# A change to a kernel

A Trainium2 kernel in raw Bass. Each change is traced through the code before it is run; then its result is given, and at the end why.

## The inputs

From the reference program:

~~~python
D_MODEL = 1024
BATCH = 1
SEQ = 256
DEPTH = 2
MEM_LEN = 256
N_BRANCHES = 4
MIX_WIDTH = D_MODEL // N_BRANCHES
HEAD_DIM = 64
MIX_HEADS = MIX_WIDTH // HEAD_DIM
NSA_CMP_LEN = 32
NSA_CMP_STRIDE = 16
NSA_SLC_LEN = 64
NSA_TOP_N = 8
NSA_WINDOW = 512
Q_BLOCK = 128
FORCE_BONUS = 1e4
N_BUCKETS = 32
MAX_DISTANCE = 128
RET_CHUNK = 128
ROPE_BASE = 10000.0
RET_NORM_EPS = 1e-5
RWKV_DECAY_LORA = 32
RWKV_AAA_LORA = 32
RWKV_GATE_LORA = 64
RWKV_GN_EPS = 64e-5
RWKV_SIZES = (MIX_WIDTH, MIX_WIDTH, MIX_WIDTH, RWKV_DECAY_LORA, RWKV_AAA_LORA, RWKV_GATE_LORA)
RWKV_COLS = sum(RWKV_SIZES)
CONV_WIDTH = 3
XA_HEADS = 4
XA_HEAD_DIM = D_MODEL // XA_HEADS
D_FF = 4 * D_MODEL
IN_SIZES = (MIX_WIDTH, 6 * HEAD_DIM, 3 * MIX_HEADS, 4 * MIX_WIDTH, RWKV_COLS, 3 * MIX_WIDTH, N_BRANCHES * D_MODEL)
IN_COLS = sum(IN_SIZES)
RMS_EPS = 1e-6
NEG_INF = -1e30
N_EVEN = (DEPTH + 1) // 2
N_ODD = DEPTH // 2
EPS = 1e-6
LRU_WIDTH = D_MODEL // 2
LRU_BLOCKS = 8
CONV_W = 4
LRU_C = 8.0
def setup_inputs(seed=0):
    out = dict(first_inputs(seed))
    for name, value in second_inputs(seed + 1).items():
        if name != "x":
            out[name + "_2"] = value
    return out
def setup_inputs(seed=0):
    import zlib
    import numpy as np
    out = dict(_drawn_inputs(seed))
    spreads = {}
    factors = {'nsa_cmp_pe': 5.785,
     'ret_norm_g': 5.321,
     'rwkv_w2': 3.366,
     'rwkv_a0': 2.883,
     'rwkv_k_k': 5.744,
     'rwkv_k_a': 4.569,
     'rwkv_ln_g': 5.78,
     'rwkv_ln_b': 6.197,
     'ln_xa_pre': 2.961,
     'ln_xa_post': 2.781,
     'ln_mlp_pre': 3.108,
     'ln_mlp_post': 3.304,
     'norm_mix_2': 6.098,
     'norm_ffn_2': 5.494,
     'norm_final_2': 8.184,
     'ev_conv_b_2': 6.596,
     'ev_ga_w_2': 3.684,
     'ev_ga_b_2': 27.174,
     'ev_gx_b_2': 8.0,
     'ev_f_b_2': 62.812,
     'od_gate_b_2': 8.0,
     'od_head_norm_2': 25.347}
    for name, (base, spread) in spreads.items():
        noise = np.random.default_rng([zlib.crc32(name.encode()), seed]).standard_normal(out[name].shape)
        drawn = base * np.exp(spread * noise) if base else spread * noise
        out[name] = jnp.asarray(drawn.astype(out[name].dtype))
    for name, factor in factors.items():
        out[name] = (out[name] * factor).astype(out[name].dtype)
    return out
~~~

## The kernel

This version passes the check below. Parts that the changes do not touch are left out, as marked.

~~~python
import math
from contextlib import ExitStack
import numpy as np
import concourse.bass as bass
from concourse import mybir
F32 = mybir.dt.float32
U32 = mybir.dt.uint32
I32 = mybir.dt.int32
ALU = mybir.AluOpType
ACT = mybir.ActivationFunctionType
AX = mybir.AxisListType.X
P = 128
D = 1024
T = 256
# ... lines 15 to 31 left out
NEXP = 8
BIG, SMALL = 128, 64
PAIRS = NEXP // 2
STEP = 256
UPS = FFE // STEP
# ... lines 37 to 177 left out
        self.sem = ctx.enter_context(nc.semaphore(name))
# ... lines 179 to 185 left out
def build(nc, a, out):
# ... lines 187 to 193 left out
    def sem(name):
        return count_of(name).sem
    def value(s, count):
        return count if loop.reg is None else loop.reg * s.per_round + count
    def up(name, by=1):
        s = count_of(name)
        s.posted += by
        if loop.reg is not None:
            loop.touched[(s, "")] = s.per_round
        return by
    def at(name):
        return value(count_of(name), count_of(name).posted)
    def due(who, name, by=1):
        s = count_of(name)
        s.taken[who] = s.taken.get(who, 0) + by
        if loop.reg is not None:
            loop.touched[(s, who)] = s.per_round
        return value(s, s.taken[who])
# ... lines 212 to 229 left out
    with ctx:
# ... lines 231 to 244 left out
        ps = ctx.enter_context(nc.psum_tensor("ps", [P, 8, 512], F32))
# ... lines 246 to 286 left out
        def hidden_b(g):
# ... lines 288 to 306 left out
        def extras(g):
            return (5, 6, 8, 9, 10) if g < (PAIRS - 1) * UPS else (5, 6)
# ... lines 309 to 312 left out
        def slots_a(p):
# ... lines 314 to 316 left out
        pick_gate = U(7, size=768).rearrange("p (s t c) -> p s t c", s=3, t=NT)
        spread = U(9, size=768).rearrange("p (s t) -> p s t", s=3)
# ... lines 319 to 362 left out
        def up_bank(i, w, part, steps):
            return 2 * w + part if i == steps - 1 else 0
# ... lines 365 to 422 left out
        for name, by in (("up_a_full0", 16 * UPS // 2), ("up_a_full1", 16 * UPS // 2), ("up_b_full0", 16 * UPS),
                         ("down_a_full0", 16 * UPS // 2), ("down_a_full1", 16 * UPS // 2), ("down_b_full0", 16 * UPS),
                         ("up_a", UPS), ("up_b", UPS), ("down_a", UPS), ("down_b", UPS), ("hidden_psum", 4 * UPS), ("hidden_act", 4 * UPS),
                         ("hidden_ready", 4 * UPS), ("gate_order", 4 * UPS)):
# ... lines 427 to 429 left out
        def _(sp):
# ... lines 431 to 480 left out
            def id_of(g, side):
                r = g // UPS + PAIRS * side
# ... lines 483 to 485 left out
            def up_slab(g, side):
                if g < PAIRS * UPS:
                    up_rings[side].load(sp, [(whole, a["od_exp_w13"][bass.ds(id_of(g, side), 1), g % UPS, :, :].rearrange("e p n -> p (e n)"))])
            def down_slab(g, side):
                if g < PAIRS * UPS:
                    down_rings[side].load(sp, [(whole, a["od_exp_w2_2"][bass.ds(id_of(g, side), 1), g % UPS, :, :].rearrange("e p n -> p (e n)"))])
# ... lines 492 to 495 left out
            for g in range(PAIRS * UPS):
# ... lines 497 to 548 left out
        def _(pe):
            mm = nc.tensor.matmul
            def tr(o, i, n):
                return nc.tensor.transpose(o, i, ident[0:n, 0:n])
# ... lines 553 to 566 left out
            def seven(w, tokens, ws, ts_, turned=False):
# ... lines 568 to 573 left out
                for part in (factors[0:4], factors[4:7]):
# ... lines 575 to 580 left out
                    for c, (lhs, rhs) in enumerate(part):
                        if c == 2 and len(part) == 4:
# ... lines 583 to 593 left out
            def norm_T(src, ts=range(NT)):
                for t in ts:
                    pe.wait_ge(sem("norm_rows"), due("pe", "norm_rows"))
                    for half in range(2):
                        b = 4 + 2 * t + half
                        for j in range(4):
                            k = 4 * half + j
                            last = tr(ps[:, b, j * P:(j + 1) * P], src[:, t, k * P:(k + 1) * P], P)
# ... lines 602 to 624 left out
            def softmax_turn(n_keys):
# ... lines 626 to 629 left out
                for h in range(4):
                    for s in range(n_st):
                        last = tr(banks(6, 2, w)[:, (h * n_st + s) * P:(h * n_st + s + 1) * P],
# ... lines 633 to 705 left out
            def retention():
# ... lines 707 to 711 left out
                for t in range(NT):
                    pe.wait_ge(sem("ret_in_sbuf"), due("pe", "ret_in_sbuf"))
                    for c in range(4):
                        last = tr(ps[:, 4 + t, c * P:(c + 1) * P], rot[:, t, c * P:(c + 1) * P], P)
# ... lines 716 to 736 left out
                for t in range(NT):
                    for k in range(2):
                        last = tr(ps[:, 5, k * T + t * P:k * T + (t + 1) * P], orow[:, t, k * P:(k + 1) * P], P)
                last.then_inc(sem("ret_in_psum"), up("ret_in_psum"))
            def rwkv(l):
# ... lines 742 to 757 left out
                for i, src in ((0, rw_B), (1, rw_K)):
                    for hp in range(2):
                        tr(ps[:, 4, (2 * i + hp) * P:(2 * i + hp + 1) * P], src[:, hp, 0:P], P)
                for n in range(NT):
                    for hp in range(2):
                        tr(ps[:, 5, (2 * n + hp) * P:(2 * n + hp + 1) * P], rw_v[:, hp, n * P:(n + 1) * P], P)
# ... lines 764 to 785 left out
                for half in range(2):
                    for q, c in of_four(half):
                        last = tr(ps[:, 6 + half, c], rw_XT[:, q, :], P)
# ... lines 789 to 846 left out
            def rwkv_outputs():
                y = U(2, size=512).rearrange("p (n x) -> p n x", n=NT)
                pe.wait_ge(sem("rwkv_out_rows"), due("pe", "rwkv_out_rows"))
                for n in range(NT):
                    for r in range(2):
                        last = tr(ps[:, 4, r * T + n * P:r * T + (n + 1) * P], y[:, n, r * P:(r + 1) * P], P)
# ... lines 853 to 927 left out
            def cross():
# ... lines 929 to 955 left out
                for t in range(NT):
                    pe.wait_ge(sem("weights_ready"), due("pe", "weights_ready"))
                    for q in range(8):
                        last = tr(banks(4 + 2 * t, 2)[:, q * P:(q + 1) * P], cross_S(t)[:, q * P:(q + 1) * P], P)
# ... lines 960 to 974 left out
            def ffn(steps, gated, edges):
# ... lines 976 to 986 left out
                def up_products(i, w, s, part):
# ... lines 988 to 993 left out
                    bank = up_bank(i, w, part, steps)
                    if bank > 1:
                        pe.wait_ge(sem("sums_ready"), due("pe", "sums_ready"))
                    elif (i, w, part) != (begun, 0, 0):
                        pe.wait_ge(sem("products_out"), due("pe", "products_out"))
                    for c, (lhs, rhs) in enumerate(factors[4 * part:4 * part + 4]):
                        if c == 2 and part == 0:
# ... lines 1001 to 1061 left out
                for w in range(1 + gated):
                    for part in range(2):
                        up_products(i, w, s, part)
# ... lines 1065 to 1070 left out
                pe.wait_ge(sem("products_out"), due("pe", "products_out", 2 * (1 + gated)))
# ... lines 1072 to 1077 left out
            def dense_pair():
                for n in range(2 * UPS + 1):
                    if n < 2 * UPS:
# ... lines 1081 to 1098 left out
                    if n < 2 * UPS:
# ... lines 1100 to 1151 left out
            def fox_turn(g):
                t, hg = fox_groups[g]
                pe.wait_ge(sem("weights_ready"), due("pe", "weights_ready"))
                for i in range(4):
                    for s2 in range(t + 1):
                        c = 512 * (g == 1) + ((t + 1) * i + s2) * P
                        last = tr(banks(6, 2)[:, c:c + P], fox_S(g)[:, i, s2 * P:(s2 + 1) * P], P)
# ... lines 1159 to 1224 left out
            for h in range(H):
                last = tr(ps[:, 3, h * P:(h + 1) * P], gla_kst[:, h, :], P)
# ... lines 1227 to 1236 left out
            rows_inputs(4)
            def head(h):
                return slice(h * T, (h + 1) * T)
            pe.wait_ge(sem("gla_v"), due("pe", "gla_v"))
            pe.wait_ge(sem("gla_in_sbuf"), due("pe", "gla_in_sbuf"))
            for h in range(H):
                last = mm(banks(6, 2)[:, head(h)], gla_rows[:, h, :], gla_v[:, 0, head(h)], start=True, stop=True)
            last.then_inc(sem("gla_in_psum"), up("gla_in_psum"))
            pe.wait_ge(sem("gla_in_sbuf"), due("pe", "gla_in_sbuf"))
            for h in range(H):
                last = mm(banks(4, 2)[:, head(h)], gla_sc[:, 2 * h, :], gla_v[:, 0, head(h)], start=True, stop=True)
            last.then_inc(sem("gla_out"), up("gla_out"))
            rows_inputs(5)
            pe.wait_ge(sem("gla_in_sbuf"), due("pe", "gla_in_sbuf"))
            for h in range(H):
                mm(banks(6, 2)[:, head(h)], gla_sc[:, 2 * h + 1, :], gla_v[:, 1, head(h)], start=True, stop=False)
                last = mm(banks(6, 2)[:, head(h)], gla_qst[:, h, :], gla_state[:, h, :], start=False, stop=True)
            last.then_inc(sem("gla_out"), up("gla_out"))
            rows_inputs(6)
            rows_inputs(7)
            def gla_turn(n):
                pe.wait_ge(sem("gla_in_sbuf"), due("pe", "gla_in_sbuf"))
                for k in range(KD):
                    last = tr(banks(4 + 2 * n, 2)[:, k * P:(k + 1) * P], gla_o[:, n, k * P:(k + 1) * P], P)
                last.then_inc(sem("gla_in_psum"), up("gla_in_psum"))
            def gla_turned(n):
                pe.wait_ge(sem("gla_in_sbuf"), due("pe", "gla_in_sbuf"))
            rows_out(merged, "sum_psum", then_T=hrows, turn=gla_turn, turned=gla_turned)
            for t in range(NT):
                take_hT(2)
                for k in range(KD):
                    last = mm(ps[:, 0, t * NEXP:(t + 1) * NEXP], hT[:, k, t * P:(t + 1) * P], routw[:, k, :], start=(k == 0), stop=(k == KD - 1))
                if t == 0:
                    norm_T(hrows, [1])
            last.then_inc(sem("router_psum"), up("router_psum"))
            before, all_ = cst[:, C_BEFORE:C_BEFORE + P], cst[:, C_ONES:C_ONES + P]
            pe.wait_ge(sem("chosen"), due("pe", "chosen"))
            mm(ps[:, 3, 0:8], all_, chosen[:, 0, :], start=True, stop=False)
            mm(ps[:, 3, 0:8], all_, chosen[:, 1, :], start=False, stop=True).then_inc(sem("slots_psum"), up("slots_psum"))
            mm(ps[:, 2, 0:8], before, chosen[:, 0, :], start=True, stop=True)
            mm(ps[:, 2, 8:16], before, chosen[:, 1, :], start=True, stop=False)
            mm(ps[:, 2, 8:16], all_, chosen[:, 0, :], start=False, stop=True).then_inc(sem("slots_psum"), up("slots_psum"))
            def up_a(g, part):
                if part == 0:
                    side["up_a"] = up_rings[0].take(pe).rearrange("p (w h k n) -> p w h k n", w=2, h=2, k=4)
                w, xs, ts_ = side["up_a"], slots_a(g // UPS).rearrange("p (h k) c -> p h k c", h=2), slot_sums(g // UPS)
                first, second = slice(0, SMALL), slice(SMALL, BIG)
# ... lines 1284 to 1291 stand in the diff
                    for k in range(4):
                        for z in range(2):
                            last = mm(ps[SMALL * z:SMALL * (z + 1), 0, c * P:(c + 1) * P], lhs[:, k, :], rhs[:, k, z * P:(z + 1) * P], start=(k == 0), stop=(k == 3))
                done = "up_a" if part else "up_products"
                last.then_inc(sem(done), up(done))
            def up_b(g):
                s, xs = up_rings[1].take(pe), slots_b(g // UPS)
                v = s.rearrange("p (w k n) -> p k w n", w=2, k=KD)
                for k in range(KD):
                    for j in range(2):
                        last = mm(ps[SMALL * j:SMALL * (j + 1), 1, 0:2 * P].rearrange("p (w n) -> p w n", w=2), xs[:, k, :], v[:, k, :, j * P:(j + 1) * P],
                                  start=(k == 0), stop=(k == KD - 1))
                last.then_inc(sem("up_b"), up("up_b"))
            def down_a(g):
                w2 = down_rings[0].take(pe).rearrange("p (j z b n) -> p j b z n", j=2, z=2, b=2)
                he, hs, ws = hidden_a(g), hidden_a_sums(g), down_a_sums
                pe.wait_ge(sem("sums_ready"), due("pe", "sums_ready", 2))
                if g and g % UPS == 0:
                    pe.wait_ge(sem("pair_summed"), due("pe", "pair_summed", 2))
                for c, (lhs, rhs) in enumerate(((he[:, 0, 0, :], w2[:, 0, 0]), (he[:, 0, 1, :], w2[:, 1, 0]), (hs[:, 3, :], w2[:, 1, 1]), (he[:, 1, 1, :], ws[:, 3]),
                                                (hs[:, 0, :], ws[:, 0]), (hs[:, 1, :], ws[:, 1]), (hs[:, 2, :], ws[:, 2]))):
                    for z in range(2):
                        last = mm(gathered_a(c)[SMALL * z:SMALL * (z + 1), :], lhs, rhs[:, z, :],
# ... lines 1315 to 1320 stand in the diff
                pe.wait_ge(sem("rows_b"), due("pe", "rows_b"))
# ... lines 1322 to 1328 stand in the diff
                        last = mm(ps[SMALL * half:SMALL * (half + 1), 6, :], he[:, j, :], w2[:, j, half * 512:(half + 1) * 512],
                                  start=(g % UPS == 0 and j == 0), stop=(g % UPS == UPS - 1 and j == 1))
                last.then_inc(sem("down_b"), up("down_b"))
            def gather_a(p, ks, bank):
                for k in ks:
                    for t in range(NT):
                        last = mm(ps[:, bank + k // 4, k % 4 * BIG:(k % 4 + 1) * BIG], hrows[:, t, k * P:(k + 1) * P], pick(p)[:, 0, t, :],
                                  start=(t == 0), stop=(t == NT - 1))
                last.then_inc(sem("slots_a_psum"), up("slots_a_psum"))
            def gather_b(p, b):
                for k in range(KD):
                    for t in range(NT):
                        last = mm(ps[:, b, k * SMALL:(k + 1) * SMALL], hrows[:, t, k * P:(k + 1) * P], pick(p)[:, 1, t, 0:SMALL],
                                  start=(t == 0), stop=(t == NT - 1))
                last.then_inc(sem("slots_a_psum"), up("slots_a_psum"))
            def turn_spread(parts):
# ... lines 1345 to 1356 stand in the diff
                    turn_spread((2,))
                if p < PAIRS - 1:
# ... lines 1359 to 1367 stand in the diff
                    last = mm(ps[:, bank + 2 * t + z, :], spread[r, s, t * P:(t + 1) * P], y_a[r, s].rearrange("p b n -> p (b n)"), start=start, stop=False, skip_group_check=True)
                return last
            def spread_b(bank, t, start):
                for half in range(2):
                    r = slice(SMALL * half, SMALL * (half + 1))
                    last = mm(ps[:, bank + 2 * t + half, :], spread[r, 2, t * P:(t + 1) * P], y_b[r, :], start=start, stop=False, skip_group_check=True)
                return last
            def scatter():
                pe.wait_ge(sem("y_a"), due("pe", "y_a", 2))
                for t in (1, 0):
                    for s in range(2):
                        spread_a(2, t, s, s == 0)
                pe.wait_ge(sem("y_b"), due("pe", "y_b"))
                for t in (1, 0):
                    spread_b(2, t, False).then_inc(sem("pair_sums"), up("pair_sums"))
            def last_scatter():
                pe.wait_ge(sem("y_b"), due("pe", "y_b"))
                spread_b(4, 1, True)
                pe.wait_ge(sem("y_a"), due("pe", "y_a"))
                spread_a(4, 1, 0, False)
                pe.wait_ge(sem("y_a"), due("pe", "y_a"))
                spread_a(4, 1, 1, False).then_inc(sem("sum_psum"), up("sum_psum"))
                spread_b(4, 0, True)
                spread_a(4, 0, 0, False)
                spread_a(4, 0, 1, False).then_inc(sem("sum_psum"), up("sum_psum"))
            pe.wait_ge(sem("most_known"), due("pe", "most_known"))
            fullest = pe.value_load(most_int, min_val=0, max_val=4096)
            before_branch, slabs_before = counts_now(), [r.taken for r in up_rings + down_rings]
            with pe.If(fullest <= 8 * BIG):
                pe.wait_ge(sem("picked"), due("pe", "picked", 2 * NT))
                gather_a(0, range(KD), 5)
                gather_b(0, 7)
                for g in range(PAIRS * UPS):
                    p, i = divmod(g, UPS)
                    if g == 0:
                        pe.wait_ge(sem("slots_a"), due("pe", "slots_a", 2))
                        up_b(g)
                    up_a(g, 0)
                    if g:
                        turn(g - 1)
                    if p and i == 1:
# ... lines 1409 to 1416 stand in the diff
                turn(PAIRS * UPS - 1)
                down_b(PAIRS * UPS - 1)
                down_a(PAIRS * UPS - 1)
                last_scatter()
            go_back(before_branch)
            for r, n in zip(up_rings + down_rings, slabs_before):
                r.taken = n
            with pe.Else():
                seed()
                pe.wait_ge(sem("ranked"), due("pe", "ranked"))
                for t in range(NT):
                    last = tr(ps[0:NEXP, 1, t * P:(t + 1) * P], gates_r[:, t, :], P)
                last.then_inc(sem("router_T_psum"), up("router_T_psum"))
                gatesT = U(4, off=64, size=T, parts=NEXP)
                pe.wait_ge(sem("router_T"), due("pe", "router_T"))
                for e in range(NEXP):
                    last = mm(ps[:, e // 2, (e % 2) * T:(e % 2 + 1) * T], sel[:, e, :], gatesT, start=True, stop=True)
                last.then_inc(sem("router_rows_psum"), up("router_rows_psum"))
                pe.wait_ge(sem("router_rows"), due("pe", "router_rows"))
                with pe.Fori(0, PAIRS) as p:
                    enter(p)
                    dense_pair()
                    leave(PAIRS)
                close("sum_psum")
        @block.scalar
        def _(act):
            def A(o, i, f=ACT.Copy, **kw):
                nc.scalar.activation(o, i, f, **kw).then_inc(sem("act_order"), up("act_order"))
                act.wait_ge(sem("act_order"), at("act_order"))
            def take():
                act.wait_ge(sem("proj_ready"), due("act", "proj_ready"))
                b = proj["act"] % PROJ
                proj["act"] += 1
                return ps[:, b, :]
            def side_gates(n):
                for u in range(gated["act"], gated["act"] + n):
                    act.wait_ge(sem("side_psum"), due("act", "side_psum"))
                    if u >= 2:
                        act.wait_ge(sem("side_summed"), due("act", "side_summed"))
                    half = gainrow[:, u % 2 * 512:(u % 2 + 1) * 512]
                    A(half[:, 0:T], ps[:, u % PROJ, 0:T], ACT.Sigmoid)
                    nc.scalar.activation(half[:, T:2 * T], ps[:, u % PROJ, T:2 * T], ACT.Copy).then_inc(sem("side_gate"), up("side_gate"))
                    act.wait_ge(sem("side_gate"), at("side_gate"))
                gated["act"] += n
                if gated["act"] == 4 * KD:
                    act.wait_ge(sem("side_summed"), due("act", "side_summed", 2))
                    gated["act"] = 0
# ... lines 1464 to 1498 left out
            def ffn_products(steps, gated):
# ... lines 1500 to 1505 left out
                for i in range(plain_steps(gated), steps):
                    for w in range(1 + gated):
                        p = products_in(i, w, gated)
                        for part, c in enumerate((slice(0, 4), slice(4, 7))):
                            act.wait_ge(sem("up_products"), due("act", "up_products"))
                            nc.scalar.activation(p[:, c, :], ps[:, up_bank(i, w, part, steps), 0:(c.stop - c.start) * P].rearrange("p (c t) -> p c t", t=P), ACT.Copy).then_inc(sem("products_out"), up("products_out"))
                            act.wait_ge(sem("products_out"), at("products_out"))
                            if w and part == 0:
# ... lines 1514 to 1517 left out
                    if i == steps - 2:
                        act.wait_ge(sem("slabB_used"), accumulated)
                        nc.scalar.activation(U(12, size=512), ps[:, 1, :], ACT.Copy).then_inc(sem("products_out"), up("products_out"))
                        act.wait_ge(sem("products_out"), at("products_out"))
# ... lines 1522 to 1758 left out
            with act.If(fullest <= 8 * BIG):
                for g in range(PAIRS * UPS):
                    act.wait_ge(sem("up_products"), due("act", "up_products"))
                    nc.scalar.activation(products_a[:, 0:4, :], ps[:, 0, 0:4 * P].rearrange("p (c n) -> p c n", n=P), ACT.Copy).then_inc(sem("products_out"), up("products_out"))
                    act.wait_ge(sem("products_out"), at("products_out"))
# ... lines 1764 to 1767 left out
                    nc.scalar.activation(products_a[:, 4:7, :], ps[:, 0, 0:3 * P].rearrange("p (c n) -> p c n", n=P), ACT.Copy).then_inc(sem("products_out"), up("products_out"))
                    act.wait_ge(sem("products_out"), at("products_out"))
# ... lines 1770 to 1773 left out
            with act.Else():
                with act.Fori(0, PAIRS) as p:
                    enter(p)
                    ffn(2 * UPS, True)
                    leave(PAIRS)
            after("sum_psum", False, (1, 0))
        @block.vector
        def _(dve):
# ... lines 1782 to 1911 left out
            def ffn_products(steps, gated):
# ... lines 1913 to 1941 left out
                def combine(i, w, d, done="dve_order"):
                    p = products_in(i, w, gated)
                    both = U(2, off=512, size=2 * P).rearrange("p (c t) -> p c t", c=2)
                    dve.wait_ge(sem("products_out"), due("dve", "products_out", 2))
# ... lines 1946 to 1962 left out
                def first_tokens():
                    dve.wait_ge(sem("slabB_used"), accumulated)
                    dve.wait_ge(sem("products_out"), due("dve", "products_out"))
# ... lines 1966 to 2470 left out
            stt(most, by_size[0:1, PAIRS:PAIRS + 1], float(BIG // SMALL), by_size[0:1, 0:1], ALU.mult, ALU.max)
# ... lines 2472 to 2482 left out
            def pick_a(p):
                for t in range(NT):
                    v.tensor_scalar(pick(p)[:, 0, t, :], slots_iota, slot_r[:, t, p:p + 1], chosen_r[:, t, p:p + 1], ALU.is_equal, ALU.mult).then_inc(sem("picked"), up("picked"))
                    dve.wait_ge(sem("picked"), at("picked"))
            def pick_b(p):
                r = PAIRS + p
                for t in range(NT):
                    v.tensor_scalar(pick(p)[:, 1, t, 0:SMALL], slots_iota[:, 0:SMALL], slot_r[:, t, r:r + 1], chosen_r[:, t, r:r + 1], ALU.is_equal, ALU.mult).then_inc(sem("picked"), up("picked"))
                    dve.wait_ge(sem("picked"), at("picked"))
            pick_a(0)
            pick_b(0)
            dve.wait_ge(sem("router_exp"), due("dve", "router_exp"))
            ts(stat[:, 44:46], stat[:, 40:42], 1.0, None, ALU.add)
            V(v.reciprocal(stat[:, 44:46], stat[:, 44:46]))
            mul(stat[:, 46:48], stat[:, 44:46], stat[:, 40:42])
            for t in range(NT):
                ts(lg[:, t, :], iota, idxf[:, t, 0:1], stat[:, 44 + t:45 + t], ALU.is_equal, ALU.mult)
                ts(gates[:, t, :], iota, idxf[:, t, 1:2], stat[:, 46 + t:47 + t], ALU.is_equal, ALU.mult)
                add(gates[:, t, :], gates[:, t, :], lg[:, t, :])
            in_order_of_rank(4, 6).then_inc(sem("ranked"), up("ranked"))
            dve.wait_ge(sem("ranked"), at("ranked"))
            fullest = dve.value_load(most_int, min_val=0, max_val=4096)
            before_branch = counts_now()
            with dve.If(fullest <= 8 * BIG):
                twice = cst[:, C_IOTA:C_IOTA + SMALL].unsqueeze(1).broadcast_to([P, 2, SMALL])
                gain = gT["norm_ffn_2"][:, 1, :].unsqueeze(2)
                def gate_a(p, s):
                    iotas = cst[:, C_IOTA + SMALL * s:C_IOTA + SMALL * (s + 1)].unsqueeze(1).broadcast_to([P, 2, SMALL])
                    for t in range(NT):
                        v.tensor_scalar(pick_gate[:, s, t, :].rearrange("p (d c) -> p d c", d=2), iotas, slot_r[:, t, p:p + 1], gates_r[:, t, p:p + 1], ALU.is_equal, ALU.mult).then_inc(sem("pick_gates"), up("pick_gates"))
                        dve.wait_ge(sem("pick_gates"), at("pick_gates"))
                def gate_b(p):
                    r = PAIRS + p
                    for t in range(NT):
                        v.tensor_scalar(pick_gate[:, 2, t, :].rearrange("p (d c) -> p d c", d=2), twice, slot_r[:, t, r:r + 1], gates_r[:, t, r:r + 1], ALU.is_equal, ALU.mult).then_inc(sem("pick_gates"), up("pick_gates"))
                        dve.wait_ge(sem("pick_gates"), at("pick_gates"))
                def then(ins):
                    ins.then_inc(sem("gate_order"), up("gate_order"))
                    dve.wait_ge(sem("gate_order"), at("gate_order"))
                def take_slots_a(p, ks, bank):
                    dve.wait_ge(sem("slots_a_psum"), due("dve", "slots_a_psum"))
                    n = len(ks)
                    v.tensor_tensor(slots_a(p)[:, ks[0]:ks[0] + n, :], banks(bank, n // 4).rearrange("p (k c) -> p k c", k=n), gain[:, ks[0]:ks[0] + n, :].broadcast_to([P, n, BIG]), ALU.mult).then_inc(sem("slots_a"), up("slots_a"))
                    dve.wait_ge(sem("slots_a"), at("slots_a"))
                def take_slots_b(p, b):
                    dve.wait_ge(sem("slots_a_psum"), due("dve", "slots_a_psum"))
                    v.tensor_tensor(slots_b(p), ps[:, b, :].rearrange("p (k c) -> p k c", k=KD), gain.broadcast_to([P, KD, SMALL]), ALU.mult).then_inc(sem("slots_a"), up("slots_a"))
# ... lines 2530 to 2536 stand in the diff
                    b11, b12, b21, b22 = xs[:, 0, :, 0:SMALL], xs[:, 0, :, SMALL:BIG], xs[:, 1, :, 0:SMALL], xs[:, 1, :, SMALL:BIG]
                    then(v.tensor_tensor(d[:, 0], b12, b11, ALU.subtract))
                    then(v.tensor_tensor(d[:, 1], b22, d[:, 0], ALU.subtract))
                    then(v.tensor_tensor(d[:, 2], b22, b12, ALU.subtract))
                    then(v.tensor_tensor(d[:, 3], b21, d[:, 1], ALU.subtract))
                def up_slab_of(g):
                    dve.wait_ge(sem(f"up_a_full{g % 2}"), 16 * (g // 2 + 1))
                    w = up_rings[0].bufs[g % 2].rearrange("p (w h k n) -> p w h k n", w=2, h=2, k=4)
                    return w[:, 0, 0], w[:, 0, 1], w[:, 1, 0], w[:, 1, 1]
                def first_up_sums(g):
                    a11, a12, a21, a22 = up_slab_of(g)
                    then(v.tensor_tensor(up_a_sums(0), a21, a22, ALU.add))
                    then(v.tensor_tensor(up_a_sums(1), up_a_sums(0), a11, ALU.subtract))
                def second_up_sums(g):
                    a11, a12, a21, a22 = up_slab_of(g)
                    then(v.tensor_tensor(up_a_sums(2), a11, a21, ALU.subtract))
                    v.tensor_tensor(up_a_sums(3), a12, up_a_sums(1), ALU.subtract).then_inc(sem("sums_ready"), up("sums_ready"))
                    dve.wait_ge(sem("sums_ready"), at("sums_ready"))
                def down_sums_of(g):
                    dve.wait_ge(sem(f"down_a_full{g % 2}"), 16 * (g // 2 + 1))
                    w2, ws = down_rings[0].bufs[g % 2].rearrange("p (j z b n) -> p j b z n", j=2, z=2, b=2), down_a_sums
                    then(v.tensor_tensor(ws[:, 0], w2[:, 0, 1], w2[:, 0, 0], ALU.subtract))
                    then(v.tensor_tensor(ws[:, 1], w2[:, 1, 1], ws[:, 0], ALU.subtract))
                    then(v.tensor_tensor(ws[:, 2], w2[:, 1, 1], w2[:, 0, 1], ALU.subtract))
                    v.tensor_tensor(ws[:, 3], w2[:, 1, 0], ws[:, 1], ALU.subtract).then_inc(sem("sums_ready"), up("sums_ready"))
                    dve.wait_ge(sem("sums_ready"), at("sums_ready"))
                def turned(g, b_first):
                    dve.wait_ge(sem("turned_b"), due("dve", "turned_b"))
                    if not b_first:
                        then(v.tensor_copy(hidden_a(g).rearrange("p s j c -> p (s j c)"), ps[:, 7, 0:2 * P]))
                    v.tensor_copy(hidden_b(g), ps[:, 7, 2 * P:3 * P]).then_inc(sem("hidden_b"), up("hidden_b"))
                    dve.wait_ge(sem("hidden_b"), at("hidden_b"))
                    if b_first:
                        then(v.tensor_copy(hidden_a(g).rearrange("p s j c -> p (s j c)"), ps[:, 7, 0:2 * P]))
                    he, hs = hidden_a(g), hidden_a_sums(g)
                    then(v.tensor_tensor(hs[:, 0, :], he[:, 1, 0, :], he[:, 1, 1, :], ALU.add))
                    then(v.tensor_tensor(hs[:, 1, :], hs[:, 0, :], he[:, 0, 0, :], ALU.subtract))
                    then(v.tensor_tensor(hs[:, 2, :], he[:, 0, 0, :], he[:, 1, 0, :], ALU.subtract))
                    v.tensor_tensor(hs[:, 3, :], he[:, 0, 1, :], hs[:, 1, :], ALU.subtract).then_inc(sem("sums_ready"), up("sums_ready"))
                    dve.wait_ge(sem("sums_ready"), at("sums_ready"))
                def join_up():
                    p, d = products_a, joined_a
                    then(v.tensor_tensor(d[:, 0:4:3, :], p[:, 1:4:2, :], p[:, 0:1, :].broadcast_to([P, 2, P]), ALU.add))
                    then(v.tensor_tensor(both_a, p[:, 2:5:2, :], d[:, 3:4, :].broadcast_to([P, 2, P]), ALU.add))
                    then(v.tensor_tensor(d[:, 1:3, :], both_a, p[:, 5:7, :], ALU.add))
                    v.tensor_tensor(d[:, 3, :], both_a[:, 1, :], p[:, 2, :], ALU.add).then_inc(sem("gate_sums"), up("gate_sums"))
                    dve.wait_ge(sem("gate_sums"), at("gate_sums"))
                def take_y_a():
                    then(v.tensor_copy(y_1, gathered_a(0)))
                    then(v.tensor_tensor(y_a[:, 0, 0, :], gathered_a(1), y_1, ALU.add))
                    then(v.tensor_tensor(y_2, gathered_a(5), y_1, ALU.add))
                    then(v.tensor_tensor(y_1, gathered_a(4), y_2, ALU.add))
                    v.tensor_tensor(y_a[:, 0, 1, :], gathered_a(2), y_1, ALU.add).then_inc(sem("y_a"), up("y_a"))
                    dve.wait_ge(sem("y_a"), at("y_a"))
                    then(v.tensor_tensor(y_3, gathered_a(6), y_2, ALU.add))
                    then(v.tensor_tensor(y_a[:, 1, 0, :], gathered_a(3), y_3, ALU.add))
                    v.tensor_tensor(y_a[:, 1, 1, :], gathered_a(4), y_3, ALU.add).then_inc(sem("y_a"), up("y_a"))
                    dve.wait_ge(sem("y_a"), at("y_a"))
                def take_y_b():
                    dve.wait_ge(sem("down_b"), due("dve", "down_b", UPS))
                    v.tensor_copy(y_b, ps[:, 6, :]).then_inc(sem("y_b"), up("y_b"))
                    dve.wait_ge(sem("y_b"), at("y_b"))
                take_slots_a(0, range(KD), 5)
                first_up_sums(0)
                take_slots_b(0, 7)
                sums_of_slots(0)
                second_up_sums(0)
                for g in range(PAIRS * UPS):
                    p, i = divmod(g, UPS)
                    if g > 1:
                        dve.wait_ge(sem("down_a"), due("dve", "down_a"))
                    if p and i == 1:
                        take_y_a()
                        take_y_b()
                    if g:
                        down_sums_of(g - 1)
                        turned(g - 1, False)
                    if p and i == 1:
                        for t in (1, 0):
                            dve.wait_ge(sem("pair_sums"), due("dve", "pair_sums"))
                            v.tensor_tensor(x[:, t, :], x[:, t, :], banks(2 + 2 * t, 2), ALU.add).then_inc(sem("pair_summed"), up("pair_summed"))
                            dve.wait_ge(sem("pair_summed"), at("pair_summed"))
                    dve.wait_ge(sem("products_out"), due("dve", "products_out"))
                    if g + 1 < PAIRS * UPS:
                        first_up_sums(g + 1)
                    dve.wait_ge(sem("silu_b"), due("dve", "silu_b"))
                    v.tensor_tensor(rows_b(g), silu_b(g), ps[:, 1, P:2 * P], ALU.mult).then_inc(sem("rows_b"), up("rows_b"))
                    dve.wait_ge(sem("rows_b"), at("rows_b"))
                    if p < PAIRS - 1:
                        if i == 2:
                            pick_a(p + 1)
                        if i == 3:
                            pick_b(p + 1)
                    if i in (3, 4):
# ... lines 2631 to 2636 stand in the diff
                        second_up_sums(g + 1)
# ... lines 2638 to 2654 stand in the diff
                take_y_b()
                dve.wait_ge(sem("down_a"), due("dve", "down_a"))
                take_y_a()
            go_back(before_branch)
            with dve.Else():
                dve.wait_ge(sem("router_T_psum"), due("dve", "router_T_psum"))
                v.tensor_copy(U(4, off=64, size=T, parts=NEXP), ps[0:NEXP, 1, 0:T]).then_inc(sem("router_T"), up("router_T"))
                dve.wait_ge(sem("router_T"), at("router_T"))
                dve.wait_ge(sem("router_rows_psum"), due("dve", "router_rows_psum"))
                grows = U(6, 2).rearrange("p (e t) -> p e t", e=NEXP)
                v.tensor_copy(U(6, 2), banks(0, 4)).then_inc(sem("router_rows"), up("router_rows"))
                dve.wait_ge(sem("router_rows"), at("router_rows"))
                with dve.Fori(0, PAIRS) as p:
                    enter(p)
                    ffn(2 * UPS, True, lambda side: U(6, 2)[:, bass.ds(p * T + side * PAIRS * T, T)])
                    leave(PAIRS)
            dve.wait_ge(sem("gainrow_loaded"), due("dve", "gainrow_loaded", 16))
            for t in (1, 0):
                plain_residual(t)
            for t in (1, 0):
                inv_rms(stat[:, t:t + 1])
                v.scalar_tensor_tensor(x[:, t, :], x[:, t, :], stat[:, t:t + 1], gainrow[:, :], ALU.mult, ALU.mult).then_inc(sem("result_rows"), up("result_rows"))
                dve.wait_ge(sem("result_rows"), at("result_rows"))
_INS = ['x', 'mem', 'ln_mix_pre', 'w_in', 'nsa_cmp_w', 'nsa_cmp_pe', 'rel_bias', 'ret_norm_g', 'rwkv_mu', 'rwkv_w0',
        'rwkv_w2', 'rwkv_a0', 'rwkv_a2', 'rwkv_g2', 'rwkv_k_k', 'rwkv_k_a', 'rwkv_r_k', 'rwkv_ln_g', 'rwkv_ln_b',
        'conv_w', 'w_branch', 'w_mix_out', 'ln_mix_post', 'ln_xa_pre', 'ln_mem', 'xa_wq', 'xa_wkv', 'xa_wo',
        'ln_xa_post', 'ln_mlp_pre', 'mlp_w1', 'mlp_w2', 'ln_mlp_post', 'norm_mix_2', 'norm_ffn_2', 'norm_final_2',
        'ev_w_in_2', 'ev_conv_w_2', 'ev_conv_b_2', 'ev_ga_w_2', 'ev_ga_b_2', 'ev_gx_w_2', 'ev_gx_b_2',
        'ev_lambda_2', 'ev_f_b_2', 'ev_w_out_2', 'ev_ffn_w1_2', 'ev_ffn_w3_2', 'ev_ffn_w2_2', 'od_w_in_2',
        'od_gate_w2_2', 'od_gate_b_2', 'od_head_norm_2', 'od_w_out_2', 'od_router_2', 'od_exp_w1_2',
        'od_exp_w3_2', 'od_exp_w2_2']
def kernel(**inputs):
    import numpy as _np
    import concourse.bacc as _bacc
    from concourse import mybir as _mybir
    from concourse.bass_utils import run_bass_kernel_spmd as _run
    nc = _bacc.Bacc("TRN2", target_bir_lowering=False, num_devices=1)
    arrays, args = {}, {}
    for name, value in (laid_out({n: inputs[n] for n in _INS}) | constants()).items():
        arrays[f"in_{name}"] = _np.ascontiguousarray(value)
    for key, value in arrays.items():
        args[key[3:]] = nc.dram_tensor(key, value.shape, _mybir.dt.from_np(value.dtype), kind="ExternalInput").ap()
    out = nc.dram_tensor("out", (1, T, D), F32, kind="ExternalOutput").ap()
    build(nc, args, out)
    r = _run(nc, [arrays], core_ids=[0])
    return r.results[0]["out"]
~~~

## The check

Each version is built for the chip and then run in the instruction-level simulator with its race detector on. The run must end, and the outputs must be finite and agree with the reference within bounds. A version can fail by a data race, a semaphore race, a deadlock, NaN or inf, wrong values, a read of memory that it has not written, or a refusal by the build. The simulator fills memory that was never written with NaN and refuses most reads of bytes that still belong to an earlier tile.

## Change 1, to the kernel above

~~~diff
--- before.py
+++ after.py
@@ -1284,8 +1284,7 @@
                 factors = ((xs[:, 0, :, first], w[:, 0, 0]), (xs[:, 1, :, first], w[:, 0, 1]), (ts_[:, 0], up_a_sums(0)), (ts_[:, 1], up_a_sums(1)),
                            (ts_[:, 2], up_a_sums(2)), (xs[:, 1, :, second], up_a_sums(3)), (ts_[:, 3], w[:, 1, 1]))
                 if g or part:
-                    free = "slots_a" if part == 0 and (g - 1) % UPS in extras(g - 1) else "products_out"
-                    pe.wait_ge(sem(free), due("pe", free))
+                    pe.wait_ge(sem("products_out"), due("pe", "products_out"))
                 for c, (lhs, rhs) in enumerate(factors[4 * part:4 * part + 4]):
                     if c == 2 and part == 0:
                         pe.wait_ge(sem("sums_ready"), due("pe", "sums_ready"))
@@ -1315,6 +1314,8 @@
                                   start=(g % UPS == 0 and c % 2 == 0), stop=(g % UPS == UPS - 1), skip_group_check=True)
                 last.then_inc(sem("down_a"), up("down_a"))
             def turn(g):
+                if g % UPS in extras(g):
+                    pe.wait_ge(sem("slots_a"), due("pe", "slots_a"))
                 pe.wait_ge(sem("hidden_a"), due("pe", "hidden_a"))
                 for half in range(2):
                     tr(ps[:, 7, half * P:(half + 1) * P], rows_a(g)[:, half, :], P)
@@ -1322,7 +1323,8 @@
                 tr(ps[:, 7, 2 * P:3 * P], rows_b(g), P).then_inc(sem("turned_b"), up("turned_b"))
             def down_b(g):
                 w2 = down_rings[1].take(pe).rearrange("p (j n) -> p j n", j=2)
-                pe.wait_ge(sem("hidden_b"), due("pe", "hidden_b"))
+                if (g + 1) % UPS not in extras(g + 1):
+                    pe.wait_ge(sem("hidden_b"), due("pe", "hidden_b"))
                 he = hidden_b(g).rearrange("p (j c) -> p j c", j=2)
                 for j in range(2):
                     for half in range(2):
@@ -1345,12 +1347,12 @@
                 pe.wait_ge(sem("pick_gates"), due("pe", "pick_gates", len(parts) * NT))
                 for i, s in enumerate(parts):
                     for t in range(NT):
-                        last = tr(ps[:, 0, (2 * i + t) * P:(2 * i + t + 1) * P], pick_gate[:, s, t, :], P)
+                        last = tr(ps[:, 7, (2 * i + t) * P:(2 * i + t + 1) * P], pick_gate[:, s, t, :], P)
                 last.then_inc(sem("slots_a_psum"), up("slots_a_psum"))
             def extra(g):
                 p, i = divmod(g, UPS)
                 if i in extras(g):
-                    pe.wait_ge(sem("products_out"), due("pe", "products_out"))
+                    pe.wait_ge(sem("hidden_b"), due("pe", "hidden_b"))
                 if i == 5:
                     turn_spread((0, 1))
                 if i == 6:
@@ -1359,9 +1361,9 @@
                     if i == 8:
                         pe.wait_ge(sem("picked"), due("pe", "picked", 2 * NT))
                     if i in (8, 9):
-                        gather_a(p + 1, range(4 * (i - 8), 4 * (i - 8) + 4), 8 - i)
+                        gather_a(p + 1, range(4 * (i - 8), 4 * (i - 8) + 4), 15 - i)
                     if i == 10:
-                        gather_b(p + 1, 0)
+                        gather_b(p + 1, 7)
             def spread_a(bank, t, s, start):
                 for z in range(2):
                     r = slice(SMALL * z, SMALL * (z + 1))
@@ -1409,8 +1411,8 @@
                         scatter()
                     if g:
                         up_b(g)
+                    extra(g)
                     up_a(g, 1)
-                    extra(g)
                     if g:
                         down_a(g - 1)
                         down_b(g - 1)
@@ -2530,7 +2532,7 @@
                     dve.wait_ge(sem("slots_a"), at("slots_a"))
                 def take_spread(s0, n):
                     dve.wait_ge(sem("slots_a_psum"), due("dve", "slots_a_psum"))
-                    v.tensor_copy(spread[:, s0:s0 + n, :].rearrange("p s t -> p (s t)"), ps[:, 0, 0:n * T]).then_inc(sem("slots_a"), up("slots_a"))
+                    v.tensor_copy(spread[:, s0:s0 + n, :].rearrange("p s t -> p (s t)"), ps[:, 7, 0:n * T]).then_inc(sem("slots_a"), up("slots_a"))
                     dve.wait_ge(sem("slots_a"), at("slots_a"))
                 def sums_of_slots(p):
                     xs, d = slots_a(p).rearrange("p (h k) c -> p h k c", h=2), slot_sums(p)
@@ -2631,6 +2633,14 @@
                         gate_a(p, i - 3)
                     if i == 5:
                         gate_b(p)
+                        take_spread(0, 2)
+                    if i == 6:
+                        take_spread(2, 1)
+                    if p < PAIRS - 1:
+                        if i in (8, 9):
+                            take_slots_a(p + 1, range(4 * (i - 8), 4 * (i - 8) + 4), 7)
+                        if i == 10:
+                            take_slots_b(p + 1, 7)
                     dve.wait_ge(sem("products_out"), due("dve", "products_out"))
                     join_up()
                     if g + 1 < PAIRS * UPS:
@@ -2638,17 +2648,8 @@
                     dve.wait_ge(sem("silu_a"), due("dve", "silu_a"))
                     v.tensor_tensor(rows_a(g), silu_a(g), joined_a[:, 2:4, :], ALU.mult).then_inc(sem("hidden_a"), up("hidden_a"))
                     dve.wait_ge(sem("hidden_a"), at("hidden_a"))
-                    if i == 5:
-                        take_spread(0, 2)
-                    if i == 6:
-                        take_spread(2, 1)
-                    if p < PAIRS - 1:
-                        if i in (8, 9):
-                            take_slots_a(p + 1, range(4 * (i - 8), 4 * (i - 8) + 4), 0)
-                        if i == 9:
-                            sums_of_slots(p + 1)
-                        if i == 10:
-                            take_slots_b(p + 1, 0)
+                    if p < PAIRS - 1 and i == 9:
+                        sums_of_slots(p + 1)
                 dve.wait_ge(sem("down_a"), due("dve", "down_a"))
                 down_sums_of(PAIRS * UPS - 1)
                 turned(PAIRS * UPS - 1, True)
~~~

### Trace

1. The hunks, in order.
- `up_a`: the choice between `slots_a` and `products_out` becomes always `products_out` (bank 0).
- `turn(g)`: adds a PE wait on `slots_a` when `g % UPS in extras(g)`, ahead of its bank 7 writes.
- `down_b(g)`: its `hidden_b` wait is skipped when `(g + 1) % UPS in extras(g + 1)`.
- `turn_spread`: output moves from bank 0 to bank 7.
- `extra`: waits `hidden_b` where it waited `products_out`.
- Gathers: the base becomes `15 - i`, and `gather_b` goes to 7.
- PE loop: `extra(g)` now stands between `up_b(g)` and `up_a(g, 1)`.
- DVE: `take_spread` reads bank 7. All takes move ahead of the second `products_out` wait and `join_up`. `sums_of_slots(p + 1)` stays after `hidden_a` at i=9.

2. Bank indices. `gather_a` writes `ps[:, bank + k // 4, ...]`. At i=8, k=0..3 and bank=7, giving 7. At i=9, k=4..7 and bank=6, giving 6+1=7. Columns are `k % 4 * BIG`, 0..511, exactly one bank. `take_slots_a(p + 1, ..., 7)` has n=4, so `banks(7, 1)` is 512 columns. `gather_b` fills 8×64=512. `turn_spread((0, 1))` fills four blocks of 128, and `take_spread(0, 2)` reads 2×256=512; `(2,)` fills 256 and 256 are read. Writers and readers agree, with nothing past bank 7.

3. Does `products_out` still balance? ACT posts two per g. PE waits none at (g=0, part 0), one at (0, 1), then two per g. The old code at g=5 waited part 0, part 1 and extra, and skipped part 0 of g=6; the new code waits part 0 and part 1 at both. Before `up_a(6, 0)` the target is 12, posted by the second copy of g=5, the last reader of bank 0. Before `up_a(5, 1)` it is 11, the first copy of g=5. Nobody else reads bank 0 in this loop now, so the bank is free each time.

4. Do `hidden_b` counts match? At loop g, `extra(g)` waits once iff `g % UPS in extras(g)`; later in that loop `down_b(g-1)` tests `(g-1+1) % UPS in extras(g)`, the same predicate, and skips. First trip: g=1, extra does not wait and `down_b(0)` does. Middle: g=5, extra takes post 5 (that of g=4), and `down_b(4)` reads its operand behind it on the same engine. At the last, `down_b(PAIRS * UPS - 1)` tests 0 against (5, 6) and waits. At g=3*UPS-1 the next index is 0, also outside. One wait per post.

5. Can `extra(g)` overwrite a hidden block still being read from bank 7? `turned(g-1, False)` copies `ps[:, 7, 0:2 * P]` inside `then`, which waits for completion, then copies `ps[:, 7, 2 * P:3 * P]` with `.then_inc(sem("hidden_b"), ...)`. The post is attached to the last bank 7 read. PE waits for it before writing; the completion-attached signal is what the Trainium skill's PSUM page asks for. No bank conflict on that side.

6. The other side: `turn(g)` in loop g+1 writes bank 7 over the extra's result. It waits `slots_a`, posted by the take itself. Counts: `take_slots_a(0)` and `take_slots_b(0)` post 1 and 2, consumed by the wait of 2 at g=0. The i=5 take posts 3 and `turn(5)` waits 3; i=6 gives 4; 8, 9, 10 give 5, 6, 7. In the last pair only 5 and 6 occur on both engines. `turn(7)` needs no `slots_a` wait, since `extra(7)` writes nothing to bank 7 and the i=6 take was waited for at `turn(6)`. The bank is handed over whole.

7. Is anything that the old `up_a` wait protected now exposed? `up_a` of a new pair reads `slots_a(p+1)` and `slot_sums(p+1)`. The takes at i=8 and 9 are waited for in `turn` during loops 9 and 10, before the next pair even if UPS were 11. `sums_of_slots(p + 1)` at i=9 precedes every later `sums_ready` post by `second_up_sums`, which `up_a` awaits at c==2; `ts_[:, 0]` is first used at that c. `up_b` of the next pair reads `slots_b(p+1)` after `turn`, hence after the i=10 take even if adjacent. These reads are ordered.

8. Does the new order deadlock? Take i=5 of pair 0. PE: `up_a(5,0)`, `turn(4)`, `up_b(5)`, then extra waits `hidden_b` of g=4. DVE reaches `turned(4)` after `down_a` of g=3 (PE's previous loop) and `down_sums_of(4)`, and it needs only `turned_b`, already issued by PE. Extra next needs four `pick_gates`, made at i=3 and 4. DVE then goes through `products_out` part 0, `silu_b`, `rows_b`, `gate_b`, and waits `slots_a_psum`, which PE has no DVE-side obstacle to posting. At i=6 `gate_b`'s two posts are already there. At i=8 `picked` is from i=2 and 3.

9. Might DVE's early take starve `up_a(5, 1)`? That one waits only for the ACT copy of part 0. ACT needs `up_products` and, for `silu_b`, the already issued `up_b(5)`; its lines between the copies are left out. Even if `silu_b` came after the second copy, PE would still issue `up_a(5, 1)`, since extra does not wait for the take. DVE afterwards gets part 1 and joins. `turn(5)` comes in loop 6, after `up_a(6, 0)`, whose `sums_ready` is posted by `second_up_sums(6)` after the take. No cycle.

10. Slab rings: where `extra(g)` waits, `up_a(g, 1)` now stands behind `hidden_b` of g-1, which stands behind `down_a_full` of slab g-1. A cycle would need SP to wait for `up_a(g)` before loading down slab g-1. The SP loop is left out, so its order is unseen; with two buffers, the up slab waiting for `up_a(g)` is slab g+2, three steps later than that down slab. It stays a small doubt.

11. SBUF overlap from the earlier takes: is `spread` (`U(9)`) still read at i=5? `scatter` for the previous pair was at i=1; its `pair_sums` posts were consumed by DVE at i=1. `spread` and `pick_gate` already had to live across several loops, so scratch such as `products_a` sharing them would corrupt them regardless of this move. `slots_a(p + 1)` is filled at i=8 while `up_a(9)` still reads pair p, which presumes another buffer; its address lines are left out. `slots_b(p + 1)` is written after `gather_b`, behind `up_b(10)` on PE.

12. Does `join_up` still find its products intact? ACT overwrites `products_a[:, 0:4]` for g+1 only after `up_products`, whose matmuls waited `sums_ready` from `second_up_sums(g+1)`, issued after `join_up(g)` completed. Intact.

13. Accumulation flags in bank 7: each gather group is start at t=0, stop at t=1, and finished before the next starts, so clearing bits bank-wide hurts none. The transposes here do not accumulate. The open groups of `down_a` and `down_b` are elsewhere: bank 6 is printed for the latter. `gathered_a`'s banks are left out, but bank 7 held the turn data amid them before. Nothing is clobbered.

14. Operand rules: DVE reads one PSUM tensor per instruction (`gain` is SBUF), fp32. Legal. Weighing: no fault found. The riskiest new access is `extra(g)` writing bank 7 between `turn(g-1)` and `turn(g)`; it is closed by `pe.wait_ge(sem("hidden_b"), ...)` before and `pe.wait_ge(sem("slots_a"), ...)` in `turn` after. What remains is the unseen SP order, a possible hang. The forecast is a pass.

Verdict before the run: it passes the check (chance of passing: 90 in 100).

### Result

The version passed the check.

## Why change 1 passed

A near version deadlocked:

~~~text
DeadlockException: Deadlock detected!
simulate(): machine quiescent with 42 timeline(s) still parked — deadlock:
  core 0 I-17208: parked on SemWait { wait: SyncWait { sync_type: semaphore, id: 237, ant_name: Some("gate_sums"), wait_mode: sem_ge_imm, wait_value: Some(16), wait_reg: None }, receive_overhead_ns: 8 }
  core 0 I-22296: parked on SemWait { wait: SyncWait { sync_type: semaphore, id: 196, ant_name: Some("slots_a_psum"), wait_mode: sem_ge_imm, wait_value: Some(3), wait_reg: None }, receive_overhead_ns: 7 }
[cut]
~~~

From that version to this one:

~~~diff
--- before.py
+++ after.py
@@ -1412,4 +1412,5 @@
                     if g:
                         up_b(g)
+                    extra(g)
                     up_a(g, 1)
                     if g:
~~~

The easiest place to break is the three-way handover of bank 7. `turned(g-1, False)` must finish reading it, `extra(g)` then fills it, and the DVE take must empty it before `turn(g)` writes there. The change moves both sides. The takes now stand before `join_up()`, and `extra(g)` stands between `up_b(g)` and `up_a(g, 1)`. The order holds by the `hidden_b` wait in `extra` and the `slots_a` wait in `turn`.

The near version lacks exactly the call `extra(g)`. Before the loop only `gather_a(0, ...)` and `gather_b(0, 7)` post `slots_a_psum`, two posts in all. The third can come only from `turn_spread((0, 1))` at i = 5, reached through `extra`. The message shows a wait for `slots_a_psum` at 3, which is `take_spread(0, 2)` on DVE. The other line, `gate_sums` at 16, is likely the scalar engine waiting for the `join_up()` that DVE never reaches; its waiting line is left out. By the code, PE would also stop in `up_a(6, 0)`, at its `sums_ready` wait, since `second_up_sums(6)` stands after the take on DVE; it would not reach `turn(5)`, and that line of the message is cut or not shown.

The rule comes from the code and the message: a wait is met only if its post is issued on a path that does not itself need that wait. Here `extra(5)` needs the `hidden_b` of g = 4 and four `pick_gates`, all posted by DVE before the take.

On a chip. No chip run of this version is shown, and a pass in the simulator leaves that open.

The trace in hindsight. The forecast was right. Step 8 decided it by following `extra(5)` and `take_spread(0, 2)` on both engines; steps 4, 5 and 6 close the counts and both sides of bank 7. Recounted: `slots_a` runs 2, 3, 4, 5, 6, 7 over the first pair, `hidden_b` gives one wait per post, and PE has met 12 loop posts of `products_out` before `up_a(6, 0)`.

Step 10 rested on the left-out SP loop; the pass settles its doubt about a hang in this simulated schedule. Step 11 rested on left-out addresses of `slots_a` and `products_a`, and argued partly from what the earlier code must already have needed; the pass settles for the simulator that no such overlap is met. Step 13 left the banks of `gathered_a` unseen.

To carry over. When a producer call and its consumer are both moved in a kernel with hand-written semaphores, count the posts available before the consumer's first wait, and check that the producer is still issued, ahead of anything that depends on that consumer. Where they share a PSUM bank with another user, find one wait on each side of the handover.
